# A change to a kernel

A Trainium2 kernel in Tile for eight cores. Each change is traced through the code before it is run; then its result is given, and at the end why.

## The inputs

From the reference program:

~~~python
D_MODEL = 2048
BATCH = 1
SEQ = 128
DEPTH = 1
DEC_BATCH = 1
DEC_SEQ = 512
PAST_LEN = 256
GRID_W = 64
N_HEADS_A = 8
HEAD_K = 128
HEAD_V = 128
WIDTH_A = N_HEADS_A * HEAD_V
N_GROUPS_B = 8
GROUP_C = 128
WIDTH_B = N_GROUPS_B * GROUP_C
MIX_WIDTH = WIDTH_A + WIDTH_B
SGU_CHUNK = 128
DELTA_CHUNK = 64
SHORT_CONV = 5
FFN_CONV = 3
D_FF = 5632
N_MOD = 6
EPS = 1e-6
QK_WIDTH = N_HEADS_A * HEAD_K
QKV_WIDTH = 2 * QK_WIDTH + WIDTH_A
IN_OFFSETS = (QKV_WIDTH, QKV_WIDTH + WIDTH_A, QKV_WIDTH + WIDTH_A + 2 * N_HEADS_A,
              QKV_WIDTH + WIDTH_A + 4 * N_HEADS_A, QKV_WIDTH + WIDTH_A + 4 * N_HEADS_A + WIDTH_B)
P_IN = QKV_WIDTH + WIDTH_A + 4 * N_HEADS_A + 2 * WIDTH_B
kernel_name = "hybrid_gdn_gmlp_flow_step"
_first_inputs = setup_float32
_narrow_inputs = setup_float32
~~~

The reference program's inputs, by name, type and shape, before any split over the cores:

~~~text
x_prompt: bfloat16 [1, 128, 2048]
x_sample: bfloat16 [1, 512, 2048]
state_fwd: bfloat16 [1, 1, 8, 128, 128]
state_bwd: bfloat16 [1, 1, 8, 128, 128]
c: bfloat16 [1, 2048]
c_ctx: bfloat16 [2048]
w_ada: bfloat16 [1, 2048, 12288]
b_ada: bfloat16 [1, 12288]
norm1_w: bfloat16 [1, 2048]
w_in: bfloat16 [1, 2048, 6176]
conv_a_w: bfloat16 [1, 1, 5, 3072]
a_log: bfloat16 [1, 2, 8]
dt_bias: bfloat16 [1, 2, 8]
gdn_norm_w: bfloat16 [1, 128]
sgu_norm_w: bfloat16 [1, 1024]
sgu_w: bfloat16 [1, 8, 128, 128]
sgu_b: bfloat16 [1, 8, 128]
w_out: bfloat16 [1, 2048, 2048]
norm2_w: bfloat16 [1, 2048]
w_up: bfloat16 [1, 2048, 11264]
ffn_conv_w: bfloat16 [1, 3, 3, 11264]
ffn_conv_b: bfloat16 [1, 11264]
w_down: bfloat16 [1, 5632, 2048]
final_norm_w: bfloat16 [2048]
~~~

## The kernel

This version passes the check below. Parts that the changes do not touch are left out, as marked.

~~~python
import ml_dtypes
import numpy as np
import concourse.bass as bass
from concourse import mybir
F32 = mybir.dt.float32
BF = mybir.dt.bfloat16
A = mybir.AluOpType
AF = mybir.ActivationFunctionType
AX = mybir.AxisListType.X
SP = {mybir.EngineType.SP}
ALLC = ("core_a", "core_b", "hbm")
GROUPS = [list(range(8))]
D = 2048
KT = 16
EPS = 1e-6
FF = 704
LEVELS = (1, 2, 4, 8, 16, 32, 64)
def input_shard_spec():
    return {
        "c": (None, ALLC),
        "c_ctx": (ALLC,),
        "w_ada": (None, ALLC, None),
# ... lines 23 to 36 left out
    ident = (p == f).astype(np.float32)
# ... lines 38 to 59 left out
def kernel(tc, ins, outs):
    nc = tc.nc
    te, ve, se, po, sy = nc.tensor, nc.vector, nc.scalar, nc.gpsimd, nc.sync
    def exchange(out, src, stream=None, **pat):
        with tc.collective(replica_groups=GROUPS, shared_outs=[out], sems=1, stream=stream) as cc:
            (recv,) = cc.sems
            inc = cc.remote_dma_broadcast_einops(out, src, remote_sem=recv, **pat)
            cc.wait_inc(recv, inc, acquire=[out])
    def gather(out, src, pattern="R p f -> S p R f", stream=None):
        exchange(out, src, stream, repeat=pattern)
    def alltoall(out, src, pattern="R p S f -> S p R f", stream=None):
        exchange(out, src, stream, rearrange=pattern)
    pid = nc.partition_id()
# ... lines 73 to 76 left out
    per = per_cm.__enter__()
# ... lines 78 to 81 left out
    def at(kb, shape, dt, name, bufs=1):
        return bg.tile(shape, dt, name=name, offset=int(kb * 1024), bufs=bufs)
    def bank(tag="f", dt=F32):
        return psp.tile([128, 512 if dt == F32 else 1024], dt, name="ps_" + tag, tag=tag)
    ca = per.tile([128, 256], BF, name="ca")
    sy.dma_start(out=ca[:], in_=ca_d[:, :])
    ident, ones = ca[:, 0:128], ca[:, 128:256]
    stA, stB, stC, stD = (per.tile([128, 128], BF, name="st" + n) for n in "ABCD")
    for st_ in (stB, stA, stD, stC):
        ve.memset(st_[:], 0.0)
    def rows(ap):
        return ap.rearrange("(a p) -> a p", p=128)
    se.dma_start(out=stB[0:2, :], in_=rows(ins["c_ctx"][:]))
    se.dma_start(out=stB[2:4, :], in_=rows(ins["c"][0, :]))
    se.dma_start(out=stA[0:96, :], in_=rows(ins["b_ada"][0, :]))
    se.dma_start(out=stA[96:112, :], in_=rows(ins["norm1_w"][0, :]))
    se.dma_start(out=stA[112:114, :], in_=rows(ins["norm2_w"][0, :]))
    se.dma_start(out=stA[114:116, :], in_=rows(ins["final_norm_w"][:]))
# ... lines 100 to 104 left out
    wab = per.tile([128, KT, 32], BF, name="wab")
    NCB = 256 + 512 + 7 * 128
    cb = per.tile([128, NCB], BF, name="cb")
# ... lines 108 to 110 left out
    adb = per.tile([128, 2, 2], BF, name="adb")
# ... lines 112 to 114 left out
    st0 = per.tile([128, 2, 128], BF, name="st0")
    sguw = per.tile([128, 128], BF, name="sguw")
    sgub = per.tile([1, 128], BF, name="sgub")
    snw = per.tile([128, 128], BF, name="snw")
    xo = per.tile([128, 5, 256], BF, name="xo")
    ada2 = [at(56 + 8 * q, [128, 2, 2048], BF, f"ada2_{q}") for q in range(4)]
    wo = at(100, [128, KT, 256], BF, "wo")
    def load_x(i):
        sy.dma_start(out=xt[i][:], in_=ins["x_prompt"][0] if i == 0 else ins["x_sample"][0, (i - 1) * 128 : i * 128, :])
    def load_w(dst, col):
        sy.dma_start(out=dst, in_=w_in[:, :, bass.ds(col + pid * 128, 128)])
    mhalf = per.tile([128, 1], F32, name="mhalf")
    po.memset(mhalf[:], -0.5)
    def rsqrt(out, src):
        po.tensor_tensor(out, src, mhalf[0 : out.shape[0], :].to_broadcast([out.shape[0], out.shape[-1]]), op=A.pow)
    with tc.manual_schedule(engines=SP):
# ... lines 131 to 137 left out
    csil = per.tile([128, 2, 2], BF, name="csil")
# ... lines 139 to 141 left out
    colA = per.tile([128, 128], F32, name="colA")
    mods = per.tile([128, 96, 2], F32, name="mods")
    def ada_mm(wtile, lo, n, pm):
        for t in range(n):
            for k in range(2):
                te.matmul(
                    pm[:, (lo + t) * 2 : (lo + t) * 2 + 2],
                    lhsT=wtile[:, k, t * 128 : (t + 1) * 128],
                    rhs=csil[:, k, :],
                    start=k == 0,
                    stop=k == 1,
                )
    def mod_sum(lo, n, rec):
        o = mods[:, lo : lo + n].rearrange("p t v -> p (t v)")
        ve.tensor_reduce(o, rec.rearrange("p r f -> p f r"), axis=AX, op=A.add)
        ve.tensor_tensor(
            mods[:, lo : lo + n],
            mods[:, lo : lo + n],
            colA[:, lo : lo + n].unsqueeze(2).to_broadcast([128, n, 2]),
            op=A.add,
        )
    ssx = per.tile([128, 6], F32, name="ssx")
    rsx = per.tile([128, 6], F32, name="rsx")
    hT = at(0, [128, KT, 640], BF, "hT")
    hflat = hT[:].rearrange("p k t -> p (k t)")
    def ss_act(i, a, b, c):
        se.activation(hflat[:, i * D + a : i * D + b], xt[i][:, a:b], AF.Square, accum_out=ssx[:, c : c + 1])
    def ss_dve(i, a, b, c):
        ve.scalar_tensor_tensor(
            hflat[:, i * D + a : i * D + b], xt[i][:, a:b], 1.0, xt[i][:, a:b], A.mult, A.mult, accum_out=ssx[:, c : c + 1]
        )
    def rstd_x(i):
        ve.tensor_scalar(rsx[:, i : i + 1], ssx[:, i : i + 1], 1.0 / D, EPS, A.mult, A.add)
        rsqrt(rsx[:, i : i + 1], rsx[:, i : i + 1])
    def scale_x(i):
        ve.tensor_scalar(xt[i][:], xt[i][:], rsx[:, i : i + 1], None, A.mult)
    first = per.tile([1, 1], BF, name="first")
    a1 = per.tile([128, 16, 2], F32, name="a1")
# ... lines 180 to 210 left out
        sy.dma_start(out=wab[:], in_=w_in[:, :, 4096:4128])
        sy.dma_start(out=cb[:], in_=cb_d[:, :])
        sy.dma_start(out=adb[:, 0, :], in_=ins["a_log"][0].rearrange("d h -> (d h)").partition_broadcast(128))
        sy.dma_start(out=adb[:, 1, :], in_=ins["dt_bias"][0].rearrange("d h -> (d h)").partition_broadcast(128))
# ... lines 215 to 218 left out
        sy.dma_start(out=stD[15:16, :], in_=ins["gdn_norm_w"][:, :])
# ... lines 220 to 223 left out
        sy.dma_start(out=snw[:], in_=ins["sgu_norm_w"][0].partition_broadcast(128))
        sy.dma_start(out=sguw[:], in_=ins["sgu_w"][0, 0])
        sy.dma_start(out=sgub[:], in_=ins["sgu_b"][0])
# ... lines 227 to 229 left out
        sy.dma_start(out=st0[:, 0, :], in_=ins["state_fwd"][0, 0, 0])
        sy.dma_start(out=st0[:, 1, :], in_=ins["state_bwd"][0, 0, 0])
# ... lines 232 to 234 left out
        sy.dma_start(out=xo[:, 0, :], in_=ins["x_prompt"][0, :, bass.ds(pid * 256, 256)])
# ... lines 236 to 246 left out
        sy.dma_start(out=stC[90:99, h * 64 : h * 64 + 64], in_=fcw[:, bass.ds(base + 640 + pid * FF, 64)])
# ... lines 248 to 266 left out
    CH = (1, 4, 2, 3, 0)
    GR = ((0, 2), (2, 4), (4, 5))
# ... lines 269 to 272 left out
    ZT = []
# ... lines 274 to 284 left out
    zm = per.tile([128, 7, 2, 128], BF, name="zm")
    wabs = per.tile([128, KT, 4], BF, name="wabs")
# ... lines 287 to 299 left out
    abt = per.tile([128, 5, 4], F32, name="abt")
    ve.tensor_copy(abt[:].rearrange("p c q -> p (c q)"), pab[:, 0:20])
    def small(name, dt=F32, shape=(128, 5, 2)):
        return per.tile(list(shape), dt, name=name)
# ... lines 304 to 335 left out
    E = per.tile([128, 5, 4, 128], BF, name="E")
# ... lines 337 to 359 left out
    colB = per.tile([128, 16], F32, name="colB")
# ... lines 361 to 369 left out
    def project(w, evac_s, evac_p):
        ps_, pp_ = bank("f"), bank("f")
        for k in range(KT):
            te.matmul(ps_[:], lhsT=w[:, k, :], rhs=hT[:, k, 128:640], start=k == 0, stop=k == KT - 1)
        for k in range(KT):
            te.matmul(pp_[:, 0:128], lhsT=w[:, k, :], rhs=hT[:, k, 0:128], start=k == 0, stop=k == KT - 1)
        evac_s(ps_[:])
        evac_p(pp_[:, 0:128])
    def conv_in(j):
        project(
            wq[:, j],
            lambda p: se.copy(xpad[:, j, 134:646], p),
            lambda p: ve.tensor_copy(xpad[:, j, 2:130], p),
        )
    def conv5(dst, i, j):
        off = 0 if i == 0 else 132 + (i - 1) * 128
        for s in range(5):
            te.matmul(
                dst, lhsT=xpad[:, j, off + s : off + s + 128], rhs=dconv[:, j * 5 + s, :], start=s == 0, stop=s == 4
            )
# ... lines 390 to 402 left out
    XX = at(47.5, [128, 5, 2, 256], BF, "XX")
    kqT = at(52.5, [128, 5, 256], BF, "kqT")
    ssq, rqk = small("ssq"), small("rqk")
    jk = per.tile([128, 128], BF, name="jk")
# ... lines 407 to 432 left out
    def ATt(i, d):
        return E[:, i, 2 * d, :]
# ... lines 435 to 441 left out
    conv5(pc[:, 0:128], 0, 2)
    se.activation(vv[:, 0], pc[:, 0:128], AF.Silu)
    pm2 = bank("f")
    for q in range(4):
        ada_mm(ada2[q], q * 16, 16, pm2)
    m2 = per.tile([128, 128], F32, name="m2")
    ve.tensor_copy(m2[:], pm2[:, 0:128])
    mr2 = at(90, [128, 8, 128], F32, "mr2")
    gather(mr2[:], m2[:])
    mod_sum(32, 64, mr2[:])
    mo = per.tile([128, 4, 2, 2], F32, name="mo")
    ve.tensor_copy(mo[:], mods[:, 32:96].rearrange("p (m t) v -> p m t v", m=4)[:, :, bass.ds(pid * 2, 2), :])
    a2 = per.tile([128, 2, 2], F32, name="a2")
    ve.scalar_tensor_tensor(
        a2[:], mo[:, 2], 1.0, colA[:, 112:114].unsqueeze(2).to_broadcast([128, 2, 2]), A.add, A.mult
    )
    wup = at(56, [128, KT, 1408], BF, "wup")
# ... lines 459 to 461 left out
        sy.dma_start(out=wup[:, :, h * 640 : h * 640 + 640], in_=wup_src[:, :, bass.ds(base + pid * FF, 640)])
# ... lines 463 to 465 left out
    def cols(ap, m, par):
        return ap.rearrange("p (b t m) -> p b t m", t=2, m=m)[:, :, par, :]
    def cols2(ap, m, par):
        return ap.rearrange("p d (b t m) -> p d b t m", t=2, m=m)[:, :, :, par, :]
    def compact(ap, m):
        return ap.rearrange("p d (b m) -> p d b m", m=m)
    for li, m in enumerate(LEVELS):
        last = m == 64
        for g, (lo, hi) in enumerate(GR):
# ... lines 475 to 477 left out
            for c in range(lo, hi):
                for d in range(2):
                    par = 1 - d
                    q = 2 * (c - lo) + d
                    te.matmul(
                        p1[:, q * 64 : q * 64 + 64],
                        lhsT=Lt[:, CH[c], d, :],
                        rhs=cols(XX[:, c, d, par * 128 : par * 128 + 128], m, par),
                        start=True,
                        stop=True,
                    )
            ve.tensor_tensor(
# ... lines 490 to 494 left out
            XS = XX[:, lo:hi].rearrange("p c d (s f) -> p (c d) s f", s=2)
            p2 = bank("g")
            if last:
                x0, x1_ = XX[:, lo:hi, 1, 0:64], XX[:, lo:hi, 0, 192:256]
                nn = (nq // 2) * 64
                te.matmul(p2[:, 0:nn], lhsT=ident, rhs=x0, start=True, stop=False)
                for c in range(lo, hi):
                    q = 2 * (c - lo)
                    o = (c - lo) * 64
                    te.matmul(
                        p1[:, 256 + o : 320 + o], lhsT=XX[:, c, 0, 0:128], rhs=z[:, q, 64:128], start=True, stop=True
                    )
                    te.matmul(
# ... lines 508 to 513 left out
                ve.tensor_tensor(x1_, x1_, p1[:, 256 : 256 + nn].rearrange("p (c m) -> p c m", m=64), op=A.add)
                se.copy(x0, p2[:, 0:nn].rearrange("p (c m) -> p c m", m=64))
                continue
            x0, x1_ = cols2(XS[:, :, 0, :], m, 0), cols2(XS[:, :, 1, :], m, 1)
            te.matmul(p2[:, 0 : nq * 64], lhsT=ident, rhs=x0, start=True, stop=False)
            for c in range(lo, hi):
                q = 2 * (c - lo)
                zf, zb = z[:, q, 0:128], z[:, q + 1, m : m + 128]
                Xf, Xb = XX[:, c, 0, 0:128], XX[:, c, 1, 128:256]
                o = q * 64
                te.matmul(p1[:, 256 + o : 320 + o], lhsT=Xf, rhs=cols(zf, m, 1), start=True, stop=True)
                te.matmul(p1[:, 320 + o : 384 + o], lhsT=zb, rhs=cols(Xb, m, 1), start=True, stop=True)
                te.matmul(p2[:, o : o + 64], lhsT=zf, rhs=cols(Xf, m, 0), start=False, stop=False)
                te.matmul(p2[:, o + 64 : o + 128], lhsT=Xb, rhs=cols(zb, m, 0), start=False, stop=c == hi - 1)
            ve.tensor_tensor(
                x1_, x1_, compact(p1[:, 256 : 256 + nq * 64].rearrange("p (q t) -> p q t", t=64), m), op=A.add
            )
            se.copy(x0, compact(p2[:, 0 : nq * 64].rearrange("p (q t) -> p q t", t=64), m))
        if li == 0:
            kdec = at(136, [128, 5, 2, 128], BF, "kdec")
# ... lines 534 to 536 left out
            for i in CH:
                for d in range(2):
                    if i > 0:
                        po.tensor_scalar(kbg[:, i, d, :], kn[:, i, :], beg[:, i, d : d + 1], 0.0, A.mult, A.add)
                        po.tensor_scalar(qdec[:, i, d, :], qn[:, i, :], egc[:, i, d : d + 1], 0.0, A.mult, A.add)
                    po.tensor_scalar(vb[:, i, d, :], vv[:, i, :], beta[:, i, d : d + 1], 0.0, A.mult, A.add)
                    po.tensor_scalar(kdec[:, i, d, :], kn[:, i, :], kdx[:, i, d : d + 1], 0.0, A.mult, A.add)
                if i > 0:
                    pQ = bank("g", BF)
                    for d in range(2):
                        te.transpose(pQ[:, d * 128 : d * 128 + 128], qdec[:, i, d, :], ident)
                    se.copy(qdT[:, i].rearrange("p d t -> p (d t)"), pQ[:, 0:256])
    def XT(i, d):
        return XX[:, CH.index(i), d, (1 - d) * 128 : (1 - d) * 128 + 128]
    for i in CH[:4]:
        pw = bank("g")
        for d in range(2):
            te.matmul(pw[:, d * 128 : d * 128 + 128], lhsT=kbg[:, i, d, :], rhs=XT(i, d), start=True, stop=True)
        se.mul(nwT[:, i].rearrange("p d t -> p (d t)"), pw[:, 0:256], -1.0)
    vn = at(52.5, [128, 5, 2, 128], BF, "vn")
    Sb = per.tile([128, 2, 4, 128], BF, name="Sb")
    Sf = at(55, [128, 2, 128], F32, "Sf")
    for s in range(4):
        for d in range(2):
            i = 1 + s if d == 0 else 4 - s
            sb = st0[:, d, :] if s == 0 else Sb[:, d, s, :]
            sf = st0[:, d, :] if s == 0 else Sf[:, d, :]
            pv = bank("g")
            te.matmul(pv[:, 0:128], lhsT=XT(i, d), rhs=vb[:, i, d, :], start=True, stop=False)
            te.matmul(pv[:, 0:128], lhsT=nwT[:, i, d, :], rhs=sb, start=False, stop=True)
            if d == 0:
                ve.tensor_copy(vn[:, i, d, :], pv[:, 0:128])
            else:
                se.copy(vn[:, i, d, :], pv[:, 0:128])
            if s < 3:
                te.matmul(pv[:, 128:256], lhsT=kdec[:, i, d, :], rhs=vn[:, i, d, :], start=True, stop=True)
                ve.scalar_tensor_tensor(
                    Sb[:, d, s + 1, :], sf, egl[:, i, d : d + 1], pv[:, 128:256], A.mult, A.add
                )
                ve.scalar_tensor_tensor(Sf[:, d, :], sf, egl[:, i, d : d + 1], pv[:, 128:256], A.mult, A.add)
    sto = per.tile([128, 2, 128], BF, name="sto")
    for d in range(2):
        pv = bank("g")
        te.matmul(pv[:, 0:128], lhsT=XT(0, d), rhs=vb[:, 0, d, :], start=True, stop=True)
        ve.tensor_copy(vn[:, 0, d, :], pv[:, 0:128])
        te.matmul(pv[:, 128:256], lhsT=kdec[:, 0, d, :], rhs=vn[:, 0, d, :], start=True, stop=True)
        se.copy(sto[:, d, :], pv[:, 128:256])
    def tokmajor(w, dst, func):
        ps_, pp_ = bank("f"), bank("f")
        for i in (1, 2, 3, 4, 0):
            o = pp_[:, 0:128] if i == 0 else ps_[:, (i - 1) * 128 : i * 128]
            for k in range(KT):
                te.matmul(
                    o, lhsT=hT[:, k, i * 128 : (i + 1) * 128], rhs=w[:, k, :], start=k == 0, stop=k == KT - 1
                )
        se.activation(dst[:, 1:5].rearrange("p c e -> p (c e)"), ps_[:], func)
        se.activation(dst[:, 0], pp_[:, 0:128], func)
    gsv = at(149, [128, 5, 128], BF, "gsv")
    uT = at(150.25, [128, 640], BF, "uT")
    sg = per.tile([128, 5, 128], BF, name="sg")
    tokmajor(wt[:, 0], gsv, AF.Gelu_apprx_tanh)
    sst = per.tile([128, 5], F32, name="sst")
    for i in range(5):
        ve.scalar_tensor_tensor(jk[:], gsv[:, i, :], 1.0, gsv[:, i, :], A.mult, A.mult, accum_out=sst[:, i : i + 1])
    ssr = per.tile([128, 8, 5], F32, name="ssr")
    gather(ssr[:], sst[:], stream="s")
    project(
        wu,
        lambda p: se.activation(uT[:, 128:640], p, AF.Gelu_apprx_tanh),
        lambda p: se.activation(uT[:, 0:128], p, AF.Gelu_apprx_tanh),
    )
    tokmajor(wt[:, 1], sg, AF.Silu)
    rsv = per.tile([128, 5], F32, name="rsv")
    ve.tensor_reduce(rsv[:], ssr[:].rearrange("p r f -> p f r"), axis=AX, op=A.add)
    ve.tensor_scalar(rsv[:], rsv[:], 1.0 / 1024, EPS, A.mult, A.add)
    rsqrt(rsv[:], rsv[:])
    pw_ = bank("f", BF)
    te.transpose(pw_[:, 0:128], sguw[:], ident)
    swT = per.tile([128, 128], BF, name="swT")
    ve.tensor_copy(swT[:], pw_[:, 0:128])
    obT = per.tile([128, 640], BF, name="obT")
    svn = at(152.75, [128, 5, 128], BF, "svn")
    pmx, pmp = bank("f"), bank("f")
    for i in range(5):
        ve.scalar_tensor_tensor(svn[:, i, :], gsv[:, i, :], rsv[:, i : i + 1], snw[:], A.mult, A.mult)
        o = pmp[:, 0:128] if i == 0 else pmx[:, (i - 1) * 128 : i * 128]
        te.matmul(o, lhsT=svn[:, i, :], rhs=swT[:], start=True, stop=False)
        te.matmul(o, lhsT=ones[0:1, :], rhs=sgub[:], start=False, stop=True)
    ve.tensor_tensor(obT[:, 128:640], pmx[:], uT[:, 128:640], op=A.mult)
    ve.tensor_tensor(obT[:, 0:128], pmp[:, 0:128], uT[:, 0:128], op=A.mult)
    obg = at(0, [128, 8, 640], BF, "obg")
    gather(obg[:], obT[:])
    pC_ = bank("f", BF)
    te.transpose(pC_[:, 0:128], stC[:], ident)
    colC = per.tile([128, 110], F32, name="colC")
    ve.tensor_copy(colC[:], pC_[:, 0:110])
    dgp = at(24, [128, 11, 9, 32], BF, "dgp")
    i32 = per.tile([128, 32], BF, name="i32")
    for q in range(4):
        ve.tensor_copy(i32[32 * q : 32 * q + 32, :], ident[32 * q : 32 * q + 32, 32 * q : 32 * q + 32])
    for ct in range(11):
        if ct < 10:
            w_ = colC[:, 0:90].rearrange("p (h t c) -> p h t c", h=2, c=5)[:, ct // 5, :, ct % 5]
        else:
            w_ = colC[:, 90:99]
        ve.tensor_tensor(
            dgp[:, ct],
            i32[:].unsqueeze(1).to_broadcast([128, 9, 32]),
            w_.unsqueeze(2).to_broadcast([128, 9, 32]),
# ... lines 646 to 648 left out
    for t in range(2):
        px = bank("f", BF)
        for i in range(5):
            te.transpose(px[:, i * 128 : (i + 1) * 128], xo[:, i, t * 128 : (t + 1) * 128], ident)
        ve.tensor_copy(xoT[:, t, :], px[:, 0:640])
    xres = at(32, [128, 2, 640], F32, "xres")
    SEG = ((0, 0, 128), (1, 128, 640))
    for t in range(2):
# ... lines 657 to 664 left out
        ve.scalar_tensor_tensor(
            xres[:, t, 128:640], ps_[:], mo[:, 0, t, 1:2], xoT[:, t, 128:640], A.mult, A.add
        )
        ve.scalar_tensor_tensor(
            xres[:, t, 0:128], pp_[:, 0:128], mo[:, 0, t, 0:1], xoT[:, t, 0:128], A.mult, A.add
        )
    sso = per.tile([128, 5], F32, name="sso")
    rso = per.tile([128, 5], F32, name="rso")
    oaS = [per.tile([128, n], BF, name=f"oaS{n}") for n in (384, 256)]
    oaG = [at(10, [128, 8, 384], BF, "oaG0"), at(16, [128, 8, 256], BF, "oaG1")]
    og = per.tile([128, 5, 128], BF, name="og")
    def out_set(chunks, lo, dst):
        po_, pto = bank("g"), bank("g", BF)
        hi = lo + len(chunks)
        for c, i in enumerate(chunks):
            o = po_[:, c * 128 : (c + 1) * 128]
            n = 0
            for d in range(2):
                s = i - 1 if d == 0 else 4 - i
                if i > 0:
                    sb = st0[:, d, :] if s == 0 else Sb[:, d, s, :]
                    te.matmul(o, lhsT=qdT[:, i, d, :], rhs=sb, start=n == 0, stop=False)
                    n += 1
                te.matmul(o, lhsT=ATt(i, d), rhs=vn[:, i, d, :], start=n == 0, stop=d == 1)
                n += 1
            se.activation(jk[:], o, AF.Square, accum_out=sso[:, lo + c : lo + c + 1])
        ve.tensor_scalar(rso[:, lo:hi], sso[:, lo:hi], 1.0 / 128, EPS, A.mult, A.add)
        rsqrt(rso[:, lo:hi], rso[:, lo:hi])
        for c, i in enumerate(chunks):
            ve.scalar_tensor_tensor(
                og[:, lo + c, :], po_[:, c * 128 : (c + 1) * 128], rso[:, lo + c : lo + c + 1], sg[:, i, :], A.mult, A.mult
            )
            te.transpose(pto[:, c * 128 : (c + 1) * 128], og[:, lo + c, :], ident)
        ve.tensor_scalar(dst, pto[:, 0 : len(chunks) * 128], colB[:, 15:16], None, A.mult)
    idf = per.tile([128, 128], F32, name="idf")
    ve.tensor_copy(idf[:], ident)
    out_set((0, 2, 3), 0, oaS[0][:])
    gather(oaG[0][:], oaS[0][:])
    out_set((1, 4), 3, oaS[1][:])
    gather(oaG[1][:], oaS[1][:], stream="b")
    x1 = at(37, [128, 2, 640], F32, "x1")
    SETS = (
        (384, ((0, 128, 0, 0), (256, 256, 128, 1))),
        (256, ((128, 128, 0, 1), (512, 128, 128, 1))),
    )
    xm = [per.tile([128, 2, 386], BF, name="xmA"), per.tile([128, 2, 256], BF, name="xmB")]
    ve.tensor_copy(xm[0][:, :, 384:386], mo[:, 1])
    h2 = [at(108, [128, 8, 2, 386], BF, "h2A"), at(120.5, [128, 8, 2, 256], BF, "h2B")]
    rsB = [at(52.5, [128, 384], F32, "rsA"), at(54, [128, 256], F32, "rsBB")]
    for si in range(2):
        N, segs = SETS[si]
        sq = at((146.5, 148)[si], [128, 2, N], BF, f"sq{si}")
        for t in range(2):
            pb = bank("f")
            for r in range(8):
                te.matmul(
                    pb[:, 0:N], lhsT=wo[:, r, t * 128 : (t + 1) * 128], rhs=oaG[si][:, r, :], start=r == 0, stop=r == 7
                )
            for c0, n, o, v in segs:
                ve.scalar_tensor_tensor(
                    x1[:, t, c0 : c0 + n],
                    pb[:, o : o + n],
                    mo[:, 0, t, v : v + 1],
                    xres[:, t, c0 : c0 + n],
                    A.mult,
                    A.add,
                )
                ve.tensor_scalar(xm[si][:, t, o : o + n], x1[:, t, c0 : c0 + n], a2[:, t, v : v + 1], None, A.mult)
                se.activation(sq[:, t, o : o + n], x1[:, t, c0 : c0 + n], AF.Square)
        gather(h2[si][:].rearrange("p r t f -> p r (t f)"), xm[si][:].rearrange("p t f -> p (t f)"), stream=(None, "b")[si])
        nt = N // 128
        pss = bank("g")
        for c in range(nt):
            for t in range(2):
                te.matmul(
                    pss[:, c : c + 1],
                    lhsT=sq[:, t, c * 128 : (c + 1) * 128],
                    rhs=ones[:, 0:1],
                    start=t == 0,
                    stop=t == 1,
                )
        ssl = per.tile([128, nt], F32, name=f"ssl{si}")
        se.copy(ssl[:], pss[:, 0:nt])
        ssg = per.tile([128, 8, nt], F32, name=f"ssg{si}")
        gather(ssg[:], ssl[:], stream="s")
        rsl = per.tile([128, nt], F32, name=f"rsl{si}")
        ve.tensor_reduce(rsl[:], ssg[:].rearrange("p r f -> p f r"), axis=AX, op=A.add)
        ve.tensor_scalar(rsl[:], rsl[:], 1.0 / D, EPS, A.mult, A.add)
        rsqrt(rsl[:], rsl[:])
        pbc = bank("g")
        for c in range(nt):
            te.matmul(
                pbc[:, c * 128 : (c + 1) * 128],
                lhsT=rsl[:, c : c + 1].to_broadcast([128, 128]),
                rhs=idf[:],
                start=True,
                stop=True,
            )
        ve.tensor_copy(rsB[si][:], pbc[:, 0:N])
    str_ = at(149, [128, 8, 256], BF, "str")
    gather(str_[:], sto[:].rearrange("p d e -> p (d e)"), stream="s")
    for d in range(2):
        sy.dma_start(out=outs[2 + d][0, 0].rearrange("h k e -> k h e"), in_=str_[:, :, d * 128 : d * 128 + 128])
    wdn = at(0, [128, 6, D], BF, "wdn")
    wd = ins["w_down"][0]
    for i in range(4):
        for j in range(4):
            sy.dma_start(
                out=wdn[32 * j : 32 * j + 32, i, :], in_=wd[128 * j + 32 * i : 128 * j + 32 * i + 32, :]
            )
    for n, b in enumerate((0, 1, 2, 4)):
        sy.dma_start(out=wdn[32 * n : 32 * n + 32, 4, :], in_=wd[512 + 32 * b : 544 + 32 * b, :])
    for n, b in enumerate((3, 5)):
        sy.dma_start(out=wdn[32 * n : 32 * n + 32, 5, :], in_=wd[512 + 32 * b : 544 + 32 * b, :])
    PADW = 660 + 130
    pads = at(129, [128, 11, PADW], BF, "pads")
    ve.memset(pads[:, :, 0:66], 0.0)
    ve.memset(pads[:, :, 594:661], 0.0)
    ve.memset(pads[:, :, 789:790], 0.0)
    ve.memset(pads[:, :, 65:659].rearrange("p c (r f) -> p c r f", f=66)[:, :, :, 0:2], 0.0)
    biasC = per.tile([128, 11, 2], F32, name="biasC")
    def pgrid(ct):
        return pads[:, ct, 0:660].rearrange("p (r f) -> p r f", r=10)
    ORDER = (4, 9, 10, 0, 1, 2, 3, 5, 6, 7, 8)
    def up(si, ct):
        N = SETS[si][0]
        M = 386 if si == 0 else 256
        ps_ = bank("f" if ct % 2 else "g")
        for k in range(KT):
            te.matmul(
                ps_[:, 0:M],
                lhsT=wup[:, k, ct * 128 : (ct + 1) * 128],
                rhs=h2[si][:, k // 2, k % 2, :],
                start=k == 0,
                stop=k == KT - 1,
            )
        if si == 0:
            ve.tensor_copy(biasC[:, ct, :], ps_[:, 384:386])
        ts = bg_ts(si)
        ve.tensor_tensor(ts[:, 0:N], ps_[:, 0:N], rsB[si][:], op=A.mult)
        g = pgrid(ct)
        if si == 0:
            se.activation(pads[:, ct, 661:789], ts[:, 0:128], AF.Identity, bias=biasC[:, ct, 0:1])
            se.activation(
                g[:, 3:7, 1:65],
                ts[:, 128:384].rearrange("p (r f) -> p r f", r=4),
                AF.Identity,
                bias=biasC[:, ct, 1:2],
            )
        else:
            for h in range(2):
                se.activation(
                    g[:, 1 + 6 * h : 3 + 6 * h, 1:65],
                    ts[:, h * 128 : h * 128 + 128].rearrange("p (r f) -> p r f", r=2),
                    AF.Identity,
                    bias=biasC[:, ct, 1:2],
                )
    cnt = [0, 0]
    def bg_ts(si):
        cnt[0] += 1
        return at(100 + 1.5 * (cnt[0] % 4), [128, 384], F32, f"ts{cnt[0]}")
    for ct in ORDER:
        up(0, ct)
    actT = at(45, [128, 6, 640], BF, "actT")
    def conv(blocks):
        pcs = [bank("f") for _ in range(4)]
        order = [(i, cg, ct) for i in range(4) for cg, ct in blocks[i]]
        for tap in range(9):
            dy, dx = tap // 3, tap % 3
            for i, cg, ct in order:
                r = slice(32 * i, 32 * i + 32)
                te.matmul(
                    pcs[i][32 * cg : 32 * cg + 32, :],
                    lhsT=dgp[r, ct, tap, :],
                    rhs=pgrid(ct)[r, dy : dy + 8, dx : dx + 64],
                    start=tap == 0,
                    stop=tap == 8,
                    tile_position=(32 * i, 32 * cg),
                    skip_group_check=True,
                )
        pcp = [bank("g") for _ in range(4)]
        for tap in range(3):
            for i, cg, ct in order:
                r = slice(32 * i, 32 * i + 32)
                te.matmul(
                    pcp[i][32 * cg : 32 * cg + 32, 0:128],
                    lhsT=dgp[r, ct, 3 + tap, :],
                    rhs=pads[r, ct, 660 + tap : 788 + tap],
                    start=tap == 0,
                    stop=tap == 2,
                    tile_position=(32 * i, 32 * cg),
                    skip_group_check=True,
                )
        return pcs, pcp
    def bcol(blocks, name):
        b = per.tile([128, 4], F32, name=name)
        for i in range(4):
            for cg, ct in blocks[i]:
                ve.tensor_copy(
                    b[32 * cg : 32 * cg + 32, i : i + 1], colC[32 * i : 32 * i + 32, 99 + ct : 100 + ct]
                )
        return b
    TAIL = (
        ((0, 4), (1, 10), (2, 9)),
        ((0, 4), (1, 10), (2, 9)),
        ((0, 4), (2, 9), (3, 10)),
        ((0, 4), (2, 9), (3, 10)),
    )
    GATE = tuple(tuple((j, j) for j in range(4)) for _ in range(4))
    VAL = tuple(tuple((j, 5 + j) for j in range(4)) for _ in range(4))
    bT, bG, bV = bcol(TAIL, "bT"), bcol(GATE, "bG"), bcol(VAL, "bV")
    def segs(pcs, pcp, i):
        return ((pcs[i][:, 0:512], 128, 640), (pcp[i][:, 0:128], 0, 128))
    def tail():
        pcs, pcp = conv(TAIL)
        gtl = at(115.5, [128, 2, 640], BF, "gtl")
        for i in range(4):
            for src, a, b in segs(pcs, pcp, i):
                if i < 2:
                    se.activation(gtl[64:96, i, a:b], src[0:32], AF.Silu, bias=bT[0:32, i : i + 1])
                    gx = gt5[i]
                    se.activation(gx[96:128, a:b], src[32:64], AF.Silu, bias=bT[32:64, i : i + 1])
                else:
                    se.activation(gt5[i - 2][64:96, a:b], src[0:32], AF.Silu, bias=bT[0:32, i : i + 1])
        for i in range(4):
            for src, a, b in segs(pcs, pcp, i):
                if i < 2:
                    ve.scalar_tensor_tensor(
                        actT[32 * i : 32 * i + 32, 4, a:b],
                        src[64:96],
                        bT[64:96, i : i + 1],
                        gtl[64:96, i, a:b],
                        A.add,
                        A.mult,
                    )
                else:
                    o = actT[64:128, 4, a:b] if i == 2 else actT[0:64, 5, a:b]
                    ve.scalar_tensor_tensor(
                        o, src[64:128], bT[64:128, i : i + 1], gt5[i - 2][64:128, a:b], A.add, A.mult
                    )
    gt5 = [at(113 + 1.25 * q, [128, 640], BF, f"gt5_{q}") for q in range(2)]
    gts = at(108, [128, 4, 640], BF, "gts")
    for n, ct in enumerate(ORDER):
        up(1, ct)
        if n == 2:
            tail()
        if n == 6:
            pcs, pcp = conv(GATE)
            for i in range(4):
                for src, a, b in segs(pcs, pcp, i):
                    se.activation(gts[:, i, a:b], src, AF.Silu, bias=bG[:, i : i + 1])
    pcs, pcp = conv(VAL)
    for i in range(4):
        for src, a, b in segs(pcs, pcp, i):
            ve.scalar_tensor_tensor(actT[:, i, a:b], src, bV[:, i : i + 1], gts[:, i, a:b], A.add, A.mult)
    KORD = (4, 5, 0, 1, 2, 3)
    yall = []
    for g, (c0, N) in enumerate(((0, 256), (256, 256), (512, 128))):
        part = at(56 + 8 * (g % 2), [128, 16, N], BF, f"part{g}")
        for t in range(16):
            ps_ = bank("fg"[t % 2])
            for n, k in enumerate(KORD):
                kk = 64 if k == 5 else 128
                te.matmul(
                    ps_[:, 0:N],
                    lhsT=wdn[0:kk, k, t * 128 : (t + 1) * 128],
                    rhs=actT[0:kk, k, c0 : c0 + N],
                    start=n == 0,
                    stop=n == 5,
                )
            if t % 2:
                se.copy(part[:, t, :], ps_[:, 0:N])
            else:
                ve.tensor_copy(part[:, t, :], ps_[:, 0:N])
        rec = at(72 + 8 * (g % 2), [128, 8, 2 * N], BF, f"rec{g}")
        alltoall(rec[:], part[:].rearrange("p (s t) f -> p s (t f)", s=8))
        pr = bank("f")
        for r in range(8):
            te.matmul(pr[:, 0 : 2 * N], lhsT=ident, rhs=rec[:, r, :], start=r == 0, stop=r == 7)
        x2 = at(129 + 2 * (g % 2), [128, 2, N], F32, f"x2_{g}")
        sq2 = at(133 + g % 2, [128, 2, N], BF, f"sq2_{g}")
        xf = at(135 + g % 2, [128, 2, N], BF, f"xf_{g}")
        for t in range(2):
            for a in range(0, N, 128):
                v = 0 if c0 + a == 0 else 1
                ve.scalar_tensor_tensor(
                    x2[:, t, a : a + 128],
                    pr[:, t * N + a : t * N + a + 128],
                    mo[:, 3, t, v : v + 1],
                    x1[:, t, c0 + a : c0 + a + 128],
                    A.mult,
                    A.add,
                )
            ve.tensor_scalar(xf[:, t, :], x2[:, t, :], colA[:, 114 + t : 115 + t], None, A.mult)
            se.activation(sq2[:, t, :], x2[:, t, :], AF.Square)
        for a in range(0, N, 128):
            ysd = per.tile([128, 258], BF, name="ysd", tag="ysd", bufs=2)
            py = bank("g", BF)
            for t in range(2):
                te.transpose(py[:, t * 128 : t * 128 + 128], xf[:, t, a : a + 128], ident)
            pz = bank("g")
            for t in range(2):
                te.matmul(pz[:, 0:1], lhsT=sq2[:, t, a : a + 128], rhs=ones[:, 0:1], start=t == 0, stop=t == 1)
            se.copy(ysd[:, 0:256], py[:, 0:256])
            ve.tensor_copy(ysd[:, 256:257], pz[:, 0:1])
            ve.tensor_tensor(ysd[:, 257:258], pz[:, 0:1], ysd[:, 256:257], op=A.subtract)
            n = (c0 + a) // 128
            yr = at(108 + 4.1875 * n, [128, 8, 258], BF, f"yr{n}")
            gather(yr[:], ysd[:])
            rsy = per.tile([128, 1], F32, name="rsy", tag="rsy", bufs=2)
            ve.tensor_reduce(rsy[:], yr[:, :, 256:258], axis=mybir.AxisListType.XY, op=A.add)
            po.tensor_scalar(rsy[:], rsy[:], 1.0 / D, EPS, A.mult, A.add)
            rsqrt(rsy[:], rsy[:])
            yo = at(88 + 4 * (n % 2), [128, 8, 256], BF, f"yo{n}")
            ve.tensor_scalar(yo[:, 0:4], yr[:, 0:4, 0:256], rsy[:], None, A.mult)
            se.mul(yo[:, 4:8], yr[:, 4:8, 0:256], rsy[:])
            dst = outs[0][0] if n == 0 else outs[1][0, (n - 1) * 128 : n * 128, :]
            sy.dma_start(out=dst, in_=yo[:].rearrange("p r f -> p (r f)"))
    ps_cm.__exit__(None, None, None)
    bg_cm.__exit__(None, None, None)
    per_cm.__exit__(None, None, None)
~~~

## The check

Each version is built for the chip and then run in the instruction-level simulator with its race detector on. The run must end, and the outputs must be finite and agree with the reference within bounds. A version can fail by a data race, a semaphore race, a deadlock, NaN or inf, wrong values, a read of memory that it has not written, or a refusal by the build. The simulator fills memory that was never written with NaN and refuses most reads of bytes that still belong to an earlier tile. Tile gives a tile its slot at its first write; tiles of one tag take their slots in the order in which the code first writes them, while other ready work may be reordered; a deadlock over slots is found when the kernel is built.

## Change 1, to the kernel above

~~~diff
--- before.py
+++ after.py
@@ -698,14 +698,14 @@
         ve.tensor_scalar(dst, pto[:, 0 : len(chunks) * 128], colB[:, 15:16], None, A.mult)
     idf = per.tile([128, 128], F32, name="idf")
     ve.tensor_copy(idf[:], ident)
-    out_set((0, 2, 3), 0, oaS[0][:])
+    out_set((0, 1, 2), 0, oaS[0][:])
     gather(oaG[0][:], oaS[0][:])
-    out_set((1, 4), 3, oaS[1][:])
+    out_set((3, 4), 3, oaS[1][:])
     gather(oaG[1][:], oaS[1][:], stream="b")
     x1 = at(37, [128, 2, 640], F32, "x1")
     SETS = (
-        (384, ((0, 128, 0, 0), (256, 256, 128, 1))),
-        (256, ((128, 128, 0, 1), (512, 128, 128, 1))),
+        (384, ((0, 128, 0, 0), (128, 256, 128, 1))),
+        (256, ((384, 256, 0, 1),)),
     )
     xm = [per.tile([128, 2, 386], BF, name="xmA"), per.tile([128, 2, 256], BF, name="xmB")]
     ve.tensor_copy(xm[0][:, :, 384:386], mo[:, 1])
@@ -805,57 +805,48 @@
         g = pgrid(ct)
         if si == 0:
             se.activation(pads[:, ct, 661:789], ts[:, 0:128], AF.Identity, bias=biasC[:, ct, 0:1])
-            se.activation(
-                g[:, 3:7, 1:65],
-                ts[:, 128:384].rearrange("p (r f) -> p r f", r=4),
-                AF.Identity,
-                bias=biasC[:, ct, 1:2],
-            )
-        else:
-            for h in range(2):
-                se.activation(
-                    g[:, 1 + 6 * h : 3 + 6 * h, 1:65],
-                    ts[:, h * 128 : h * 128 + 128].rearrange("p (r f) -> p r f", r=2),
-                    AF.Identity,
-                    bias=biasC[:, ct, 1:2],
-                )
+        se.activation(
+            g[:, 1 + 4 * si : 5 + 4 * si, 1:65],
+            ts[:, N - 256 : N].rearrange("p (r f) -> p r f", r=4),
+            AF.Identity,
+            bias=biasC[:, ct, 1:2],
+        )
     cnt = [0, 0]
     def bg_ts(si):
         cnt[0] += 1
         return at(100 + 1.5 * (cnt[0] % 4), [128, 384], F32, f"ts{cnt[0]}")
-    for ct in ORDER:
-        up(0, ct)
     actT = at(45, [128, 6, 640], BF, "actT")
-    def conv(blocks):
+    def conv(blocks, si):
         pcs = [bank("f") for _ in range(4)]
         order = [(i, cg, ct) for i in range(4) for cg, ct in blocks[i]]
+        r0, nr = ((0, 3), (3, 5))[si]
         for tap in range(9):
             dy, dx = tap // 3, tap % 3
             for i, cg, ct in order:
                 r = slice(32 * i, 32 * i + 32)
                 te.matmul(
-                    pcs[i][32 * cg : 32 * cg + 32, :],
+                    pcs[i][32 * cg : 32 * cg + 32, 0 : nr * 64],
                     lhsT=dgp[r, ct, tap, :],
-                    rhs=pgrid(ct)[r, dy : dy + 8, dx : dx + 64],
+                    rhs=pgrid(ct)[r, r0 + dy : r0 + dy + nr, dx : dx + 64],
                     start=tap == 0,
                     stop=tap == 8,
                     tile_position=(32 * i, 32 * cg),
                     skip_group_check=True,
                 )
-        pcp = [bank("g") for _ in range(4)]
-        for tap in range(3):
-            for i, cg, ct in order:
-                r = slice(32 * i, 32 * i + 32)
-                te.matmul(
-                    pcp[i][32 * cg : 32 * cg + 32, 0:128],
-                    lhsT=dgp[r, ct, 3 + tap, :],
-                    rhs=pads[r, ct, 660 + tap : 788 + tap],
-                    start=tap == 0,
-                    stop=tap == 2,
-                    tile_position=(32 * i, 32 * cg),
-                    skip_group_check=True,
-                )
-        return pcs, pcp
+        if si == 0:
+            for tap in range(3):
+                for i, cg, ct in order:
+                    r = slice(32 * i, 32 * i + 32)
+                    te.matmul(
+                        pcs[i][32 * cg : 32 * cg + 32, 192:320],
+                        lhsT=dgp[r, ct, 3 + tap, :],
+                        rhs=pads[r, ct, 660 + tap : 788 + tap],
+                        start=tap == 0,
+                        stop=tap == 2,
+                        tile_position=(32 * i, 32 * cg),
+                        skip_group_check=True,
+                    )
+        return pcs
     def bcol(blocks, name):
         b = per.tile([128, 4], F32, name=name)
         for i in range(4):
@@ -873,54 +864,50 @@
     GATE = tuple(tuple((j, j) for j in range(4)) for _ in range(4))
     VAL = tuple(tuple((j, 5 + j) for j in range(4)) for _ in range(4))
     bT, bG, bV = bcol(TAIL, "bT"), bcol(GATE, "bG"), bcol(VAL, "bV")
-    def segs(pcs, pcp, i):
-        return ((pcs[i][:, 0:512], 128, 640), (pcp[i][:, 0:128], 0, 128))
-    def tail():
-        pcs, pcp = conv(TAIL)
-        gtl = at(115.5, [128, 2, 640], BF, "gtl")
+    NA = 320
+    def conv_tail(si):
+        pcs = conv(TAIL, si)
+        gtl = at(115.5 + 1.25 * si, [128, 2, NA], BF, f"gtl{si}")
+        gt5 = [at(113 + 1.25 * si + 0.625 * q, [128, NA], BF, f"gt5{si}_{q}") for q in range(2)]
+        c = slice(si * NA, si * NA + NA)
         for i in range(4):
-            for src, a, b in segs(pcs, pcp, i):
-                if i < 2:
-                    se.activation(gtl[64:96, i, a:b], src[0:32], AF.Silu, bias=bT[0:32, i : i + 1])
-                    gx = gt5[i]
-                    se.activation(gx[96:128, a:b], src[32:64], AF.Silu, bias=bT[32:64, i : i + 1])
-                else:
-                    se.activation(gt5[i - 2][64:96, a:b], src[0:32], AF.Silu, bias=bT[0:32, i : i + 1])
+            src = pcs[i][:, 0:NA]
+            if i < 2:
+                se.activation(gtl[64:96, i, :], src[0:32], AF.Silu, bias=bT[0:32, i : i + 1])
+                se.activation(gt5[i][96:128, :], src[32:64], AF.Silu, bias=bT[32:64, i : i + 1])
+            else:
+                se.activation(gt5[i - 2][64:96, :], src[0:32], AF.Silu, bias=bT[0:32, i : i + 1])
         for i in range(4):
-            for src, a, b in segs(pcs, pcp, i):
-                if i < 2:
-                    ve.scalar_tensor_tensor(
-                        actT[32 * i : 32 * i + 32, 4, a:b],
-                        src[64:96],
-                        bT[64:96, i : i + 1],
-                        gtl[64:96, i, a:b],
-                        A.add,
-                        A.mult,
-                    )
-                else:
-                    o = actT[64:128, 4, a:b] if i == 2 else actT[0:64, 5, a:b]
-                    ve.scalar_tensor_tensor(
-                        o, src[64:128], bT[64:128, i : i + 1], gt5[i - 2][64:128, a:b], A.add, A.mult
-                    )
-    gt5 = [at(113 + 1.25 * q, [128, 640], BF, f"gt5_{q}") for q in range(2)]
-    gts = at(108, [128, 4, 640], BF, "gts")
-    for n, ct in enumerate(ORDER):
-        up(1, ct)
-        if n == 2:
-            tail()
-        if n == 6:
-            pcs, pcp = conv(GATE)
-            for i in range(4):
-                for src, a, b in segs(pcs, pcp, i):
-                    se.activation(gts[:, i, a:b], src, AF.Silu, bias=bG[:, i : i + 1])
-    pcs, pcp = conv(VAL)
-    for i in range(4):
-        for src, a, b in segs(pcs, pcp, i):
-            ve.scalar_tensor_tensor(actT[:, i, a:b], src, bV[:, i : i + 1], gts[:, i, a:b], A.add, A.mult)
+            src = pcs[i][:, 0:NA]
+            if i < 2:
+                ve.scalar_tensor_tensor(
+                    actT[32 * i : 32 * i + 32, 4, c], src[64:96], bT[64:96, i : i + 1], gtl[64:96, i, :], A.add, A.mult
+                )
+            else:
+                o = actT[64:128, 4, c] if i == 2 else actT[0:64, 5, c]
+                ve.scalar_tensor_tensor(
+                    o, src[64:128], bT[64:128, i : i + 1], gt5[i - 2][64:128, :], A.add, A.mult
+                )
+    gts = [at(108 + 2.5 * si, [128, 4, NA], BF, f"gts{si}") for si in range(2)]
+    def conv_gate(si):
+        pcs = conv(GATE, si)
+        for i in range(4):
+            se.activation(gts[si][:, i, :], pcs[i][:, 0:NA], AF.Silu, bias=bG[:, i : i + 1])
+    def conv_val(si):
+        pcs = conv(VAL, si)
+        for i in range(4):
+            ve.scalar_tensor_tensor(
+                actT[:, i, si * NA : si * NA + NA], pcs[i][:, 0:NA], bV[:, i : i + 1], gts[si][:, i, :], A.add, A.mult
+            )
     KORD = (4, 5, 0, 1, 2, 3)
-    yall = []
-    for g, (c0, N) in enumerate(((0, 256), (256, 256), (512, 128))):
-        part = at(56 + 8 * (g % 2), [128, 16, N], BF, f"part{g}")
+    DOWN = (
+        (0, 320, ((0, 96, 128), (96, 96, 224), (192, 128, 0))),
+        (320, 192, ((0, 96, 320), (96, 96, 416))),
+        (512, 128, ((0, 128, 512),)),
+    )
+    def down(g):
+        c0, N, _ = DOWN[g]
+        part = at((56, 66, 72)[g], [128, 16, N], BF, f"part{g}")
         for t in range(16):
             ps_ = bank("fg"[t % 2])
             for n, k in enumerate(KORD):
@@ -936,50 +923,77 @@
                 se.copy(part[:, t, :], ps_[:, 0:N])
             else:
                 ve.tensor_copy(part[:, t, :], ps_[:, 0:N])
-        rec = at(72 + 8 * (g % 2), [128, 8, 2 * N], BF, f"rec{g}")
+        rec = at((76, 86, 92)[g], [128, 8, 2 * N], BF, f"rec{g}")
         alltoall(rec[:], part[:].rearrange("p (s t) f -> p s (t f)", s=8))
-        pr = bank("f")
-        for r in range(8):
-            te.matmul(pr[:, 0 : 2 * N], lhsT=ident, rhs=rec[:, r, :], start=r == 0, stop=r == 7)
-        x2 = at(129 + 2 * (g % 2), [128, 2, N], F32, f"x2_{g}")
-        sq2 = at(133 + g % 2, [128, 2, N], BF, f"sq2_{g}")
-        xf = at(135 + g % 2, [128, 2, N], BF, f"xf_{g}")
+        return rec
+    def finish_tokens(g, rec):
+        c0, N, tiles = DOWN[g]
+        x2 = at((129, 131.5, 133)[g], [128, 2, N], F32, f"x2_{g}")
+        sq2 = at((134, 135.25, 136)[g], [128, 2, N], BF, f"sq2_{g}")
+        xf = at((136.5, 137.75, 138.5)[g], [128, 2, N], BF, f"xf_{g}")
         for t in range(2):
-            for a in range(0, N, 128):
-                v = 0 if c0 + a == 0 else 1
+            pr = bank("fg"[t])
+            for r in range(8):
+                te.matmul(
+                    pr[:, 0:N], lhsT=ident, rhs=rec[:, r, t * N : t * N + N], start=r == 0, stop=r == 7
+                )
+            for o, n, c in ((0, 192, 128), (192, 128, 0)) if g == 0 else ((0, N, c0),):
+                v = 1 if c else 0
                 ve.scalar_tensor_tensor(
-                    x2[:, t, a : a + 128],
-                    pr[:, t * N + a : t * N + a + 128],
-                    mo[:, 3, t, v : v + 1],
-                    x1[:, t, c0 + a : c0 + a + 128],
-                    A.mult,
-                    A.add,
-                )
-            ve.tensor_scalar(xf[:, t, :], x2[:, t, :], colA[:, 114 + t : 115 + t], None, A.mult)
+                    x2[:, t, o : o + n], pr[:, o : o + n], mo[:, 3, t, v : v + 1], x1[:, t, c : c + n], A.mult, A.add
+                )
+            se.mul(xf[:, t, :], x2[:, t, :], colA[:, 114 + t : 115 + t])
             se.activation(sq2[:, t, :], x2[:, t, :], AF.Square)
-        for a in range(0, N, 128):
-            ysd = per.tile([128, 258], BF, name="ysd", tag="ysd", bufs=2)
-            py = bank("g", BF)
+        nt = len(tiles)
+        ysd = at((139, 140.75, 142)[g], [128, nt, 258], BF, f"ysd{g}")
+        if nt > 1:
+            ve.memset(ysd[96:128], 0.0)
+        pz = bank("g")
+        for q, (o, n, _) in enumerate(tiles):
+            py = bank("f", BF)
             for t in range(2):
-                te.transpose(py[:, t * 128 : t * 128 + 128], xf[:, t, a : a + 128], ident)
-            pz = bank("g")
+                te.transpose(py[0:n, t * 128 : t * 128 + 128], xf[:, t, o : o + n], ident)
             for t in range(2):
-                te.matmul(pz[:, 0:1], lhsT=sq2[:, t, a : a + 128], rhs=ones[:, 0:1], start=t == 0, stop=t == 1)
-            se.copy(ysd[:, 0:256], py[:, 0:256])
-            ve.tensor_copy(ysd[:, 256:257], pz[:, 0:1])
-            ve.tensor_tensor(ysd[:, 257:258], pz[:, 0:1], ysd[:, 256:257], op=A.subtract)
-            n = (c0 + a) // 128
-            yr = at(108 + 4.1875 * n, [128, 8, 258], BF, f"yr{n}")
-            gather(yr[:], ysd[:])
-            rsy = per.tile([128, 1], F32, name="rsy", tag="rsy", bufs=2)
-            ve.tensor_reduce(rsy[:], yr[:, :, 256:258], axis=mybir.AxisListType.XY, op=A.add)
-            po.tensor_scalar(rsy[:], rsy[:], 1.0 / D, EPS, A.mult, A.add)
-            rsqrt(rsy[:], rsy[:])
-            yo = at(88 + 4 * (n % 2), [128, 8, 256], BF, f"yo{n}")
-            ve.tensor_scalar(yo[:, 0:4], yr[:, 0:4, 0:256], rsy[:], None, A.mult)
-            se.mul(yo[:, 4:8], yr[:, 4:8, 0:256], rsy[:])
-            dst = outs[0][0] if n == 0 else outs[1][0, (n - 1) * 128 : n * 128, :]
-            sy.dma_start(out=dst, in_=yo[:].rearrange("p r f -> p (r f)"))
+                te.matmul(
+                    pz[0:n, q : q + 1], lhsT=sq2[:, t, o : o + n], rhs=ones[:, 0:1], start=t == 0, stop=t == 1
+                )
+            se.copy(ysd[0:n, q, 0:256], py[0:n, 0:256])
+            ve.tensor_copy(ysd[0:n, q, 256:257], pz[0:n, q : q + 1])
+            ve.tensor_tensor(ysd[0:n, q, 257:258], pz[0:n, q : q + 1], ysd[0:n, q, 256:257], op=A.subtract)
+        yr = at((108, 120.25, 108)[g], [128, 8, nt * 258], BF, f"yr{g}")
+        gather(yr[:], ysd[:].rearrange("p q f -> p (q f)"))
+        yv = yr[:].rearrange("p r (q f) -> p r q f", q=nt)
+        rsy = per.tile([128, nt], F32, name=f"rsy{g}")
+        for q, (o, n, c) in enumerate(tiles):
+            ve.tensor_reduce(rsy[0:n, q : q + 1], yv[0:n, :, q, 256:258], axis=mybir.AxisListType.XY, op=A.add)
+        ve.tensor_scalar(rsy[:], rsy[:], 1.0 / D, EPS, A.mult, A.add)
+        rsqrt(rsy[:], rsy[:])
+        for q, (o, n, c) in enumerate(tiles):
+            yo = at(24 + 4 * ((g * 3 + q) % 3), [128, 8, 256], BF, f"yo{g}_{q}")
+            ve.tensor_scalar(yo[0:n, 0:5], yv[0:n, 0:5, q, 0:256], rsy[0:n, q : q + 1], None, A.mult)
+            se.mul(yo[0:n, 5:8], yv[0:n, 5:8, q, 0:256], rsy[0:n, q : q + 1])
+            dst = outs[0][0] if c == 0 else outs[1][0, c - 128 : c - 128 + n, :]
+            sy.dma_start(out=dst, in_=yo[0:n].rearrange("p r f -> p (r f)"))
+    for ct in ORDER:
+        up(0, ct)
+    for n, ct in enumerate(ORDER):
+        up(1, ct)
+        if n == 1:
+            conv_tail(0)
+        if n == 3:
+            conv_gate(0)
+        if n == 5:
+            conv_val(0)
+        if n == 8:
+            conv_tail(1)
+            conv_gate(1)
+    conv_val(1)
+    recs = [down(0)]
+    recs.append(down(1))
+    finish_tokens(0, recs[0])
+    recs.append(down(2))
+    finish_tokens(1, recs[1])
+    finish_tokens(2, recs[2])
     ps_cm.__exit__(None, None, None)
     bg_cm.__exit__(None, None, None)
     per_cm.__exit__(None, None, None)
~~~

### Trace

1. The hunks, in order.
 - `out_set` chunk tuples become (0,1,2) and (3,4), and `SETS` follows. It touches `oaS`, `x1`, `xm`, `h2` and their column maps.
 - `up` writes four grid rows per set through one activation into `pads`.
 - `conv(blocks, si)` computes 3 or 5 rows, puts the prompt conv at columns 192:320 of the same "f" banks, and drops the four "g" banks.
 - `conv_tail`, `conv_gate` and `conv_val` replace `tail` and the inline code. New tiles are `gtl{si}`, `gt5{si}_{q}` and `gts{si}`; `actT` gets a new column order.
 - `DOWN` and `down` replace the head of the old loop, with new offsets for `part` and `rec`.
 - `finish_tokens` replaces the rest: `pr` per t, packed `ysd{g}`, `yr{g}`, `rsy{g}` of shape [128, nt], and `yo`.
 - The schedule at the end reorders the calls.

2. Token sets. Does every chunk land in its own columns? `out_set((0, 1, 2), 0, ...)` fills columns 0, 128, 256 with chunks 0, 1, 2. The segments `(0, 128, 0, 0), (128, 256, 128, 1)` map these to tokens 0–127 and 128–383. Set 1, `(384, 256, 0, 1)`, maps chunks 3 and 4 to 384–639. All 640 columns of `x1` are written once, and `sso[:, lo + c]` uses columns 0–2 and 3–4.

3. `up`. For si=0, N=384, so `ts[:, N - 256 : N]` is 128:384, into g rows 1–4. For si=1, N=256 gives 0:256, into rows 5–8. Grid rows 0–3 are tokens 128–383, so this agrees with step 2.

4. `conv` halo: does half 0 need rows not yet written? With r0=0, nr=3, dy=2 the window is rows 2–4, so rows 0–4 are read: row 0 is zeroed by the memset and 1–4 come from `up(0, ct)`, all eleven of which precede the loop. Half 1 reads rows 3–7 at dy=0 and 5–9 at dy=2; row 9 is zeroed (594 onward). `conv_tail(1)` runs at n=8, after ct 4, 9, 10 (n=0,1,2). `conv_gate(1)` needs ct 0–3, done at n=6, and `conv_val(1)` comes after the loop. No row is missing.

5. PSUM bits in `conv`. The prompt group starts with `start=tap == 0` in a bank × quadrant that holds the grid sums. The Trainium skill's PSUM page says such a start clears bits, not data, over the bank × quadrant. The nine grid taps of that quadrant are all issued earlier, and matmuls start and complete in program order, so nothing later accumulates onto columns 0:192. Row tiles i stay in separate banks `pcs[i]`, so two row tiles never share one. That suspicion fails.

6. Uncovered partitions of the tail banks. For i=0,1 the column groups are 0, 1, 2, and the readers take `src[0:32]`, `src[32:64]`, `src[64:96]`. For i=2,3 the groups are 0, 2, 3, with readers `src[0:32]` and `src[64:128]`. `gt5[i - 2][64:128]` has 64:96 from i=2,3 and 96:128 from i=0,1, all written in the first loop. `actT` row groups match the old ones, and columns `c` are 0:320 or 320:640.

7. Space in the arena, in KiB. `gts` 2.5 each: 108–110.5–113. `gt5` 0.625 each: 113–115.5. `gtl` 1.25 each: 115.5–118. All lie over `h2A` (108–120.06), whose last reader, `up(0, ...)`, comes before. `part`: 56–66, 66–72, 72–76; `rec`: 76–86, 86–92, 92–96, all over `wup` (56–100), read last by `up(1, 8)`. `yr0` 108–120.09, `yr1` 120.25–128.31, `yr2` 108–112.03 after `yr0` is consumed in `finish_tokens(0)`. `x2` 129–134, `sq2` 134–136.5, `xf` 136.5–139 and `ysd` 139–142.5 lie over `pads`, read last by `conv_val(1)`. `yo` 24–36 lies over `dgp` and `xres`, both spent, and ends below `x1` at 37. No tile is read after its bytes are taken.

8. Down columns. `actT` 0:192 holds tokens 128–319, 192:320 the prompt, 320:640 tokens 320–639. In `finish_tokens(0)` the pairs `(0, 192, 128), (192, 128, 0)` pick the right `x1` columns and v = 1, 0. For g=1 and 2, c = c0 = 320 and 512. Output tiles 128, 224, 0; 320, 416; 512 cover all 640 tokens with counts 96, 96, 128, 96, 96, 128. `rec[:, r, t * N : t * N + N]` agrees with the packing `s (t f)`.

9. Packed `ysd`. For n=96 only partitions 0–95 of a q are written. Does the gather then send unwritten bytes? `ve.memset(ysd[96:128], 0.0)` fills the rest before the copies when nt > 1; for g=2, n=128 covers all. For q=2 of g=0, rows 96–127 are then overwritten by real data. So `yr` is fully written. The `pz` and `py` reads use `0:n`, which the matmuls and transposes wrote.

10. `rsy`. The new tile is `rsy = per.tile([128, nt], F32, name=f"rsy{g}")`. Who writes all of it? The only writer before the arithmetic is `ve.tensor_reduce(rsy[0:n, q : q + 1], ...)`. For g=0: q=0 writes partitions 0–95 of column 0, q=1 partitions 0–95 of column 1, q=2 all 128 of column 2. No memset covers `rsy`, and the name `rsy0` occurs nowhere else in the printed code.
 Next comes `ve.tensor_scalar(rsy[:], rsy[:], 1.0 / D, EPS, A.mult, A.add)`, whose input is the whole [128, 3]. It reads partitions 96–127 of columns 0 and 1, 64 words nobody wrote. `rsqrt(rsy[:], rsy[:])` repeats it on the pow result. For g=1, nt=2 with both tiles n=96, so partitions 96–127 are unwritten in both columns. Only g=2 is clean.

11. Could the gap be harmless? The consumers take `rsy[0:n, q : q + 1]`, so the bad lanes never reach `yo` or an output. The instruction still reads bytes this tile never wrote: NaN fill, or an earlier tile's bytes. The old code had a [128, 1] reduce over all 128 partitions, so it had no such gap. No schedule removes it, since no writer exists.

12. Remaining places. `pr`, `pz` and `py` use tags "f" and "g" in issue order, each read soon after its write, so no slot cycle appears. `se.mul(xf..., colA[:, ...])` uses a per-partition fp32 pointer, legal for ScalarE. `pz` and `ysd` in the subtract give one PSUM and one SBUF input. The pool setup is left out and is not guessed at.

13. Weighing. Tokens, halo rows, PSUM groups and offsets close on printed lines. One fault is certain on every schedule: the full-tile `tensor_scalar` on `rsy0` reads 64 unwritten words, first met in `finish_tokens(0)`. Because the lanes are discarded, outputs would be right; the expected failure is the uninitialised read itself, with a NaN report as the nearest alternative.

Verdict before the run: it reads memory that it has not written, or goes out of bounds (chance of passing: 10 in 100).

### Result

The version read memory that it had not written, or went out of bounds.

~~~text
concourse.bass_interp.WorkerFailure: Worker process crashed during simulation: 2 (exit code 1), 3 (exit code 1), 4 (exit code 1), 5 (exit code 1), 6 (exit code 1), 8 (exit code 1)
Worker 2 raised RuntimeError: Attempt to read data for sbuf tensor rsy0_3919 (id: 178) accessed memory that's partially uninitialized
(The other workers' errors are in this exception's `raised`, and on stderr.)
~~~

## Trying a fix

Step 10 found this fault: rsy0_3919 is the [128, 3] tile of g=0, whose partitions 96–127 in columns 0 and 1 no reduce writes before the full-tile tensor_scalar reads them. Since step 9 shows yr0 fully written, reducing all 128 partitions supplies them, for rsy1 too.

~~~diff
--- before.py
+++ after.py
@@ -966,5 +966,5 @@
         rsy = per.tile([128, nt], F32, name=f"rsy{g}")
         for q, (o, n, c) in enumerate(tiles):
-            ve.tensor_reduce(rsy[0:n, q : q + 1], yv[0:n, :, q, 256:258], axis=mybir.AxisListType.XY, op=A.add)
+            ve.tensor_reduce(rsy[:, q : q + 1], yv[:, :, q, 256:258], axis=mybir.AxisListType.XY, op=A.add)
         ve.tensor_scalar(rsy[:], rsy[:], 1.0 / D, EPS, A.mult, A.add)
         rsqrt(rsy[:], rsy[:])
~~~

Each column of rsy is now written on all 128 partitions, three for g=0, two for g=1 and one for g=2. The padding rows of a 96-token tile sum to 0.0, become EPS and give about 1000, finite and never read by yo. No space or instruction is added. What remains is a fault behind the stop, in the output scaling, the later groups or the numerical comparison; the recounted offsets and token columns make it unlikely. Chance of passing: 87 in 100.

The patched version passed the check.

The pass confirms that the partly written `rsy` tiles were the only fault the check met; no chip ran the patched version. The patch cures the unwritten read, keeps the whole change and adds no instruction or wait. The reduce now also sums padding rows whose results nobody uses. A `ve.memset` of `rsy` before the loop, or cutting `tensor_scalar` and `rsqrt` to `0:n` per tile, are other places to mend.

## Why change 1 failed

The deciding rule comes from the message: a `tensor_scalar` read that touches any unwritten byte of its tile is refused, whether or not the value is used later. Before the change, `rsy` was a [128, 1] tile for each block of 128 tokens, and its reduce covered all 128 partitions.

On a chip the words would hold stale data, but the Trainium skill's VectorE page makes each partition an independent lane, and every consumer takes `rsy[0:n, q : q + 1]`. Outputs would be unharmed (not run).

The trace in hindsight. The verdict before the run was right. Step 10 decided it, and step 9 had already shown the padded rows defined in `yr`, though it says nothing of `rsy`.

Step 10 is false in "`rsqrt(rsy[:], rsy[:])` repeats it on the pow result". The input of `rsqrt` is the `tensor_scalar` result, which writes all 384 words of `rsy0`, so the undefined values are carried on there, not read unwritten again.

The halo rows of step 4, the arena offsets of step 7 and the token maps of step 8 recount as stated. Since the patched version differs from the failing one only in the reduce line, the doubts about `conv` sharing a bank, the offsets and the slots are settled for the check, not for the chip. Step 12 left the pool setup open.

To carry over. When a full-height tile is split into parts of fewer than 128 partitions, compare the written partitions of each small statistics tile with the operand range of every later instruction on it, even where the extra lanes are discarded.
